# A change to a kernel

A Trainium2 kernel in raw Bass. Each change is traced through the code before it is run; then its result is given, and at the end why.

## The inputs

From the reference program:

~~~python
D_MODEL = 1024
BATCH = 1
SEQ = 256
DEPTH = 1
DEC_BATCH = 8
DEC_SEQ = 1
PAST_LEN = 2048
PAGE_SIZE = 128
MIX_W = D_MODEL
CONV_W = MIX_W // 2
CONV_GROUPS = 4
CONV_K = 3
RET_W = MIX_W // 2
RET_HEADS = 4
RET_HD = RET_W // RET_HEADS
RET_CHUNK = 128
ROPE_BASE = 10000.0
PROJ_W = 3 * CONV_W + 4 * RET_W
N_EXPERTS = 32
TOP_K = 4
D_FF = D_MODEL
SWIGLU_LIMIT = 7.0
SWIGLU_ALPHA = 1.702
EXPERT_BLOCK = 128
RMS_EPS = 1e-6
GN_EPS = 1e-5
kernel_name = "hymba_conv_retention_moe_step"
_drawn_inputs = setup_inputs
def setup_inputs(seed: int = 0) -> dict:
    key = jax.random.key(seed)
    ks = jax.random.split(key, 20)
    f32 = jnp.float32
    nrm = lambda k, s, sc: jax.random.normal(k, s, f32) * sc
    return {
        "x_prompt": nrm(ks[0], (BATCH, SEQ, D_MODEL), 1.0),
        "x_sample": nrm(ks[1], (DEC_BATCH, DEC_SEQ, D_MODEL), 1.0),
        "state_conv": nrm(ks[2], (DEPTH, DEC_BATCH, CONV_K - 1, CONV_W), 1.0),
        "state_ret": nrm(ks[3], (DEPTH, DEC_BATCH, RET_HEADS, RET_HD, RET_HD), 0.5),
        "norm_mix": 1.0 + nrm(ks[4], (DEPTH, D_MODEL), 0.02),
        "w_in": nrm(ks[5], (DEPTH, D_MODEL, PROJ_W), D_MODEL ** -0.5),
        "conv_w": nrm(ks[6], (DEPTH, CONV_K, CONV_W), CONV_K ** -0.5),
        "ret_norm": 1.0 + nrm(ks[7], (DEPTH, RET_W), 0.02),
        "w_out": nrm(ks[8], (DEPTH, MIX_W, D_MODEL), MIX_W ** -0.5),
        "norm_ffn": 1.0 + nrm(ks[9], (DEPTH, D_MODEL), 0.02),
        "w_router": nrm(ks[10], (DEPTH, D_MODEL, N_EXPERTS), D_MODEL ** -0.5),
        "b_router": nrm(ks[11], (DEPTH, N_EXPERTS), 0.01),
        "w_up": nrm(ks[12], (DEPTH, N_EXPERTS, D_MODEL, 2 * D_FF), D_MODEL ** -0.5),
        "b_up": nrm(ks[13], (DEPTH, N_EXPERTS, 2 * D_FF), 0.01),
        "w_down": nrm(ks[14], (DEPTH, N_EXPERTS, D_FF, D_MODEL), D_FF ** -0.5),
        "b_down": nrm(ks[15], (DEPTH, N_EXPERTS, D_MODEL), 0.01),
        "norm_final": 1.0 + nrm(ks[16], (D_MODEL,), 0.02),
    }
def setup_inputs(seed=0):
    import zlib
    import numpy as np
    out = dict(_drawn_inputs(seed))
    spreads = {}
    factors = {'ret_norm': 4.154, 'b_router': 2.799, 'b_up': 8.0, 'b_down': 22.117, 'norm_final': 8.176}
    for name, (base, spread) in spreads.items():
        noise = np.random.default_rng([zlib.crc32(name.encode()), seed]).standard_normal(out[name].shape)
        drawn = base * np.exp(spread * noise) if base else spread * noise
        out[name] = __import__('jax').numpy.asarray(drawn.astype(out[name].dtype))
    for name, factor in factors.items():
        out[name] = (out[name] * factor).astype(out[name].dtype)
    return out
~~~

## The kernel

This version passes the check below. Parts that the changes do not touch are left out, as marked.

~~~python
from contextlib import ExitStack
import concourse.bass as bass
from concourse import mybir
F32 = mybir.dt.float32
BF16 = mybir.dt.bfloat16
I32 = mybir.dt.int32
U32 = mybir.dt.uint32
ALU = mybir.AluOpType
ACT = mybir.ActivationFunctionType
AX = mybir.AxisListType
P = 128
D = 1024
SEQ = 256
NS = 8
T = SEQ + NS
CT = 3
CONV_W = 512
HEADS = 4
HD = 128
CHUNK = 128
PROJ = 7 * 512
E = 32
TOP = 4
FF = 1024
KT = D // P
CAP = 64
OVER = -(-T // CAP)
# ... lines 28 to 31 left out
W = 256
UC = 4
DC = 2
CPR = UC + DC
FIRST = CPR
RING = 9
TOK = [(0, 128), (128, 128), (256, NS)]
XC, GB, GC, Q, K, V, G = range(7)
ORDER = [K, Q, V, GC, XC, G, GB]
def hybrid_layer(nc, x_prompt, x_sample, state_conv, state_ret, norm_mix, w_in, conv_w, ret_norm, w_out,
                 norm_ffn, w_router, b_router, w_up, b_up, w_down, b_down, norm_final,
# ... lines 43 to 50 stand in the diff
                return ctx.enter_context(nc.sbuf_tensor(name, shape, dt))
            return sb
# ... lines 53 to 60 stand in the diff
        x_tok = sb("x_tok", [P, CT, D])
        h_tok = sb("h_tok", [P, CT, D])
        vec = sb("vec", [P, 104])
        pick = sb("pick", [P, CT, CAP])
        pick_b = sb("pick_b", [P, CT, CAP], BF16)
# ... lines 66 to 68 left out
        bias_up = sb("bias_up", [P, E, 2, KT])
        counts = sb("counts", [P, E], I32)
        most = sb("most", [P, 1], I32)
        bank = top.enter_context(nc.psum_tensor("bank", [P, 8, 512], F32))
        xn = ring_b[:, 2, 0:CT * D].rearrange("p (c d) -> p c d", c=CT)
# ... lines 74 to 76 left out
        landed = [sem(f"landed{s}") for s in range(RING)]
        slots_in = sem("slots_in")
        pick_ready = sem("pick_ready")
        out_done = sem("out_done")
        stream = [("u", 0, j) for j in range(UC)]
        for n in range(1, E):
# ... lines 83 to 93 stand in the diff
            def carve(pair, *shape):
                size = int(np.prod(shape))
                view = ring_b[:, pair, carved[pair]:carved[pair] + size]
                carved[pair] += size
                if len(shape) == 2:
                    return view.rearrange("p (a b) -> p a b", a=shape[0])
                return view.rearrange("p (a b c) -> p a b c", a=shape[0], b=shape[1])
            w_ring = ring_b[:, 2, :].rearrange("p (s k w) -> p s k w", s=2, k=KT)
            xnt = carve(0, KT, T)
            kr = carve(0, HEADS, T)
            rope = carve(0, 2, T)
# ... lines 105 to 116 stand in the diff
            u_pad = sb("u_pad", [P, HEADS, SEQ + 2])
            packed = sb("packed", [P, 3, NS * HEADS])
            u_s = sb("u_s", [P, HEADS, NS])
            k_tok = sb("k_tok", [P, 2, HEADS, HD])
            small = sb("small", [P, 16])
            state = ring_a[:, 5, :].rearrange("p (d e) -> p d e", e=HD)
            outer = ring_a[:, 4, :].rearrange("p (d e) -> p d e", e=HD)
# ... lines 124 to 126 left out
            v_part = h_tok[:, 1, 64:64 + HD]
            o_part = h_tok[:, 1, 192:192 + HD]
# ... lines 129 to 135 stand in the diff
            UPPER, MEAN, ONES, DECAY = 0, 1, 2, 3
            TOKEN_BANK = ((2, 3, 4), (5, 6, 4))
            decay = square[:, DECAY:DECAY + HEADS, :]
# ... lines 139 to 141 left out
            rows_in = sem("rows_in")
# ... lines 143 to 149 left out
            x_scaled = sem("x_scaled")
            rows_t = sem("rows_t")
            vec_ready = sem("vec_ready")
            xnt_psum = sem("xnt_psum")
# ... lines 154 to 187 left out
            lg_psum = sem("lg_psum")
# ... lines 189 to 203 left out
            lg_copied = sem("lg_copied")
            scale_ready = sem("scale_ready")
# ... lines 206 to 212 stand in the diff
            idxf = rt[:, 228:228 + CT * TOP].rearrange("p (c k) -> p c k", c=CT)
            gsum = rt[:, 252:252 + CT]
            mask = rt[:, 256:256 + CT * E].rearrange("p (c e) -> p c e", c=CT)
            ONEH = CT * TOP * E
            onehot = qr[:, :, :].rearrange("p h n -> p (h n)")[:, 0:ONEH].rearrange("p (c k e) -> p c k e", c=CT, k=TOP)
            prod = vt[:, :, :].rearrange("p h n -> p (h n)")[:, 0:ONEH].rearrange("p (c k e) -> p c k e", c=CT, k=TOP)
            idx8 = sb("idx8", [P, CT, 8], U32)
            b_up_sb = ring_a[0:E, 3, 0:2 * FF]
# ... lines 221 to 225 left out
            def mix_src(j):
                if j < 2 * len(ORDER):
                    at = ORDER[j // 2] * 512 + j % 2 * W
                    return w_in_v[:, :, at:at + W]
                j -= 2 * len(ORDER)
                return w_out_v[:, :, j * W:(j + 1) * W]
            def store_states(sp):
# ... lines 233 to 237 left out
                sp.dma_start(conv_prompt[0, 0], nc_rows[0:2, :]).then_inc(out_done, 16)
                sp.dma_start(conv_sample[0, :, 1, :], nc_rows[2:2 + NS, :]).then_inc(out_done, 16)
            @block.sync
            def _(sp):
                sp.dma_start(x_tok[:, 0, :], x_prompt[0, 0:P]).then_inc(x_in[0], 16)
                sp.dma_start(ident[:], c_square[:, 0, :]).then_inc(ident_in, 16)
# ... lines 244 to 246 left out
                sp.dma_start(rows[0:8, :], norm_mix.rearrange("a (k p) -> (a k) p", p=P)).then_inc(rows_in, 16)
                sp.dma_start(rows[8:12, :], ret_norm.rearrange("a (k p) -> (a k) p", p=P)).then_inc(rows_in, 16)
# ... lines 249 to 255 stand in the diff
                sp.dma_start(zeta[:], c_xi[:, HEADS, 0:HEADS]).then_inc(const_in, 16)
                sp.dma_start(route[:], c_route).then_inc(const_in, 16)
# ... lines 258 to 263 left out
                sp.dma_start(b_up_sb, b_up[0]).then_inc(bu_in, 16)
                sp.dma_start(conv_sample[0, :, 0, :], state_conv[0, :, 1, :]).then_inc(out_done, 16)
                for j in range(2, 2 * len(ORDER) + 4):
# ... lines 267 to 271 left out
                    if j >= 5:
# ... lines 273 to 279 left out
                        if j % 2 and k < 5:
                            sp.dma_start(ring_a[:, k, :], chunk_src(stream[k])).then_inc(landed[k], 16)
# ... lines 282 to 287 stand in the diff
                pool.memset(x_tok[:, 2, :], 0.0).then_inc(x_zero, 1)
                pool.memset(minus_half[:], -0.5).then_inc(g_chain, 1)
# ... lines 290 to 296 left out
                def scale(summed, at):
                    for c, (t0, n) in enumerate(TOK):
                        pool.wait_ge(summed, c + 1)
                        root(small[0:n, at + 3 + c:at + 4 + c], small[0:n, at + c:at + c + 1], RMS_EPS, n).then_inc(scale_ready, 1)
# ... lines 301 to 307 left out
            def _(pe):
                def turn(out, in_, n):
                    return pe.transpose(out, in_, ident[0:n, 0:n])
                pe.wait_ge(ident_in, 16)
                for k in range(KT):
                    for c, (t0, n) in enumerate(TOK):
                        if k == 0:
                            pe.wait_ge(x_scaled, c + 1)
# ... lines 316 to 323 stand in the diff
                        mm = turn(bank[:, k, t0:t0 + n], h_tok[0:n, c, k * P:(k + 1) * P], n)
                    mm.then_inc(xnt_psum, 1)
                def project(j):
                    for m in range(4):
                        i = 4 * j + m
                        slot = i // 2 % 2
                        if m % 2 == 0:
                            pe.wait_ge(win[slot], 16 * (i // 4 + 1))
# ... lines 332 to 337 left out
                        for k in range(KT):
                            mm = pe.matmul(bank[:, i % 4, 0:T], w_ring[:, slot, k, m % 2 * P:(m % 2 + 1) * P],
                                           xnt[:, k, :], start=(k == 0), stop=(k == KT - 1))
# ... lines 341 to 345 left out
                pe.wait_ge(const_in, 16 * 5)
                pe.wait_ge(xnt_ready, KT)
# ... lines 348 to 355 stand in the diff
                pe.wait_ge(k_rot, 1)
                pe.wait_ge(proj_out, 12)
                pe.wait_ge(q_rot, 1)
                pe.wait_ge(s_packed, 3)
                for a in range(3):
                    mm = turn(bank[0:HEADS * NS, 7, a * HD:(a + 1) * HD], packed[:, a, :], P)
                mm.then_inc(s_tok_psum, 1)
                pe.wait_ge(bu_ready, 1)
                for b, (src, c) in enumerate(((kr, 0), (kr, 1), (vt, 0), (vt, 1))):
                    if b == 3:
                        pe.wait_ge(s_tok, 1)
                    for h in range(HEADS):
                        mm = turn(bank[:, 4 + b, h * HD:(h + 1) * HD], src[:, h, c * P:(c + 1) * P], P)
# ... lines 369 to 371 left out
                for c in range(2):
                    for h in range(HEADS):
                        at = slice(c * CHUNK, (c + 1) * CHUNK)
                        mm = pe.matmul(bank[:, 6 + c, h * P:(h + 1) * P], kr[:, h, at], qr[:, h, at],
# ... lines 376 to 379 left out
                for c in range(2):
                    for h in range(HEADS):
                        mm = pe.matmul(bank[:, 6 + c, h * P:(h + 1) * P], k_tok[:, c, h, :], v_tok[:, c, h, :],
# ... lines 383 to 404 left out
                for h in range(HEADS):
                    pe.matmul(bank[:, 4 + h, 0:T], square[:, MEAN, :], tmp[:, h, :],
                              start=True, stop=True).then_inc(mean_psum, 1)
                next(last)
                for h in range(HEADS):
                    pe.wait_ge(dev_ready, h + 1)
                    pe.matmul(bank[:, 4 + h, 0:T], square[:, MEAN, :], vt[:, h, :],
# ... lines 412 to 414 left out
                for m in range(4):
                    mm = turn(bank[0:2 + NS, 4, m * P:(m + 1) * P], nc_t[:, m, :], P)
# ... lines 417 to 420 left out
                def by_token(m):
# ... lines 422 to 425 left out
                    for c, (t0, n) in enumerate(TOK):
                        turn(bank[0:n, TOKEN_BANK[m // 4][c], (m % 4) * P:(m % 4 + 1) * P], xnt[:, m, t0:t0 + n],
# ... lines 428 to 430 left out
                    pe.matmul(bank[0:E, 7, 0:T], w_rt[:, m, :], xnt[:, m, :], start=(m == 0),
                              stop=(m == KT - 1)).then_inc(lg_psum, 1)
                for m in range(KT):
                    slot = m // 2 % 2
                    if m % 2 == 0:
                        pe.wait_ge(win[slot], 16 * (len(ORDER) + m // 4 + 1))
# ... lines 437 to 440 left out
                    for k in (4, 5, 6, 7, 0, 1, 2, 3):
                        for c, (t0, n) in enumerate(TOK) if k == 0 else ():
                            pe.matmul(bank[:, m % 2, t0:t0 + n], x_tok[0:n, c, m * P:(m + 1) * P], ident[0:n, 0:n],
# ... lines 444 to 449 left out
                        mm = pe.matmul(bank[:, m % 2, 0:T], w_ring[:, slot, k, m % 2 * P:(m % 2 + 1) * P],
# ... lines 451 to 454 left out
                by_token(KT - 1)
                pe.wait_ge(lg_copied, 1)
                for c, (t0, n) in enumerate(TOK):
                    mm = turn(bank[0:n, 0, c * E:(c + 1) * E], lg_rows[:, t0:t0 + n], E)
                mm.then_inc(lg_psum, 1)
# ... lines 460 to 462 left out
                pe.matmul(bank[:, 3, 0:CT * E], square[:, UPPER, :], flat, start=True, stop=False)
                for b in range(1, CT):
                    mm = pe.matmul(bank[:, 3, b * E:CT * E], square[:, ONES, :], flat[:, 0:(CT - b) * E],
                                   start=False, stop=(b == CT - 1))
                mm.then_inc(rank_psum, 1)
                for c in range(CT):
                    mm = pe.matmul(bank[:, 4, 0:E], square[:, ONES, :], mask[:, c, :],
# ... lines 470 to 472 left out
            def _(act):
# ... lines 474 to 478 left out
                for c, (t0, n) in enumerate(TOK):
                    act.wait_ge(x_in[c], 16)
                    if c:
                        act.wait_ge(ssq_done, c)
# ... lines 483 to 490 stand in the diff
                    act.wait_ge(xnt_psum, k + 1)
                    nc.scalar.activation(xnt[:, k, :], bank[:, k, 0:T], ACT.Copy,
                                         scale=vec[:, k:k + 1]).then_inc(xnt_ready, 1)
                def out(j, dst, fn=ACT.Copy):
# ... lines 495 to 497 left out
                out(0, kr)
                act.wait_ge(bu_psum, 1)
                nc.scalar.activation(bias_up[:].rearrange("p e h j -> p (h j) e"),
                                     bank[:, 6, :].rearrange("p (j e) -> p j e", e=E), ACT.Copy).then_inc(bu_ready, 1)
                out(1, qr)
                out(2, vt)
                act.wait_ge(s_tok_psum, 1)
                nc.scalar.activation(sample32, bank[0:HEADS * NS, 7, 0:3 * HD].rearrange("p (a d) -> p a d", a=3),
                                     ACT.Copy).then_inc(s_tok, 1)
# ... lines 507 to 510 left out
                for b, dst in ((0, k_tok), (1, k_tok), (2, v_tok), (3, v_tok)):
                    act.wait_ge(kv_tok_psum, b + 1)
                    for h in range(HEADS):
                        ins = nc.scalar.activation(dst[:, b % 2, h, :], bank[:, 4 + b, h * HD:(h + 1) * HD], ACT.Copy,
# ... lines 515 to 518 left out
                for c in range(2):
                    act.wait_ge(o_psum, c + 1)
                    nc.scalar.activation(tmp[:, :, c * P:(c + 1) * P],
                                         bank[:, 4 + c, :].rearrange("p (h n) -> p h n", h=HEADS),
                                         ACT.Copy).then_inc(o_ready, 1)
# ... lines 524 to 532 left out
                nc.scalar.activation(nc_rows, bank[0:2 + NS, 4, :], ACT.Copy).then_inc(ncv_rows, 1)
                def squares(half):
                    for c, (t0, n) in enumerate(TOK):
                        act.wait_ge(ht_psum1, 3 * (4 * half + 3) + c + 1)
                        i = CT * half + c
                        if i:
                            act.wait_ge(ssq2, i)
                        at = (6, 9)[half] + c
                        nc.scalar.activation(junk[0:n, 0:2, :], bank[0:n, TOKEN_BANK[half][c], :]
                                             .rearrange("p (a b) -> p a b", a=2), ACT.Square, scale=D ** -0.5,
                                             accum_out=small[0:n, at:at + 1]).then_inc(ssq2, 1)
                for m in range(KT):
                    act.wait_ge(wo_psum, m + 1)
                    nc.scalar.activation(xnt[:, m, :], bank[:, m % 2, 0:T], ACT.Copy).then_inc(wo_out, 1)
# ... lines 547 to 550 left out
                act.wait_ge(lg_psum, KT)
                nc.scalar.activation(lg_rows, bank[0:E, 7, 0:T], ACT.Copy).then_inc(lg_copied, 1)
# ... lines 553 to 556 left out
                for c, (t0, n) in enumerate(TOK):
                    act.wait_ge(h_ready, CT + c + 1)
                    if c == 0:
                        act.wait_ge(wo_psum, KT)
                    nc.scalar.activation(xn[0:n, c, :], h_tok[0:n, c, :], ACT.Copy,
# ... lines 562 to 567 left out
            def _(dve):
# ... lines 569 to 604 left out
                tt(q_xi, qr[:, :, CHUNK:2 * CHUNK], xi[:], ALU.mult).then_inc(q_rot, 1)
# ... lines 606 to 667 left out
                for h in range(HEADS):
                    ts(sg[:, h, :], sg[:, h, :], vec[:, 8 + h:9 + h], None, ALU.mult).then_inc(v_chain, 1)
# ... lines 670 to 691 left out
                for half in range(2):
                    for c, (t0, n) in enumerate(TOK):
                        dve.wait_ge(ht_psum1, 3 * (4 * half + 3) + c + 1)
                        dve.wait_ge(ssq2, CT * half + c + 1)
                        nc.vector.tensor_copy(h_tok[0:n, c, half * 512:(half + 1) * 512],
                                              bank[0:n, TOKEN_BANK[half][c], :]).then_inc(h_ready, 1)
                dve.wait_ge(scale_ready, CT + 1)
                dve.wait_ge(lg_psum, KT + 1)
# ... lines 700 to 709 left out
                tt(gate, top, top8[:, :, 0:1].broadcast_to([P, CT, TOP]), ALU.subtract).then_inc(top_ready, 1)
# ... lines 711 to 728 left out
                tt(pick[:], slots[:, 0:CAP].rearrange("p (a s) -> p a s", a=1).broadcast_to([P, CT, CAP]),
                   rankm[:, :, 0:1].broadcast_to([P, CT, CAP]), ALU.is_equal).then_inc(pick_ready, 1)
# ... lines 731 to 735 left out
                link(nc.vector.tensor_reduce(most[:], counts[:], AX.X, ALU.max))
                link(tt(prod.rearrange("p c k e -> p (c k) e"), onehot.rearrange("p c k e -> p (c k) e"),
                        gate.rearrange("p c (k a) -> p (c k) a", a=1).broadcast_to(each), ALU.mult))
                link(nc.vector.tensor_reduce(gates[:], prod.rearrange("p c k e -> p c e k"), AX.X, ALU.add))
        with ExitStack() as ph:
            sb = make(ph)
            xg = sb("xg", [P, 512])
            xs = sb("xs", [P, 2, KT, CAP])
            h_rows = sb("h_rows", [P, FF])
            hb = sb("hb", [P, 2, KT, CAP])
            sig = sb("sig", [P, KT, CAP])
            av = sb("av", [P, KT, CAP])
# ... lines 748 to 752 left out
            b_down_sb = g_fin[0:E, :]
            rest = [ring_b[:, 2, CT * D:4 * FF], h_rows[:], ring_b[:, 2, CT * D:4 * FF]]
            st = sb("st", [P, 16])
            weighted = [h_rows[:, 0:512], h_rows[:, 512:1024], xg[0:NS, :]]
            rest_ready = [sem(f"rest_ready{c}") for c in range(CT)]
            second = [sem(f"second{c}") for c in range(CT)]
            split_done = sem("split_done")
            mm_done = sem("mm_done")
            xg_psum = sem("xg_psum")
# ... lines 762 to 784 left out
            bd_in = sem("bd_in")
            gf_in = sem("gf_in")
            last_in = [sem(f"last_in{p}") for p in range(2)]
# ... lines 788 to 797 left out
            stored = sem("stored")
            block = ph.enter_context(nc.Block())
# ... lines 800 to 815 stand in the diff
                k = eng.alloc_register(f"rounds_{eng.engine.name}")
                eng.reg_mov(k, 0)
                with eng.If(greatest > CAP):
                    with eng.Fori(1, OVER) as r:
                        if at_round is not None:
                            at_round(r)
                        with eng.Fori(0, E) as e:
                            count = eng.value_load(counts[0:1, bass.ds(e, 1)], min_val=0, max_val=T)
                            with eng.If(count > r * CAP):
                                body(e, eng.snap(k, min_val=0, max_val=E * OVER))
                                eng.reg_add(k, k, 1)
                    if after is not None:
                        after(eng.snap(k, min_val=0, max_val=E * OVER))
# ... lines 829 to 855 stand in the diff
                    sp.wait_ge(fin_rows, c + 1)
                    sp.dma_start(y_prompt[0, c * P:(c + 1) * P, :], h_tok[:, c, :]).then_inc(stored, 16)
# ... lines 858 to 861 left out
                sp.wait_ge(out_done, 16 * 3)
# ... lines 863 to 878 left out
            def _(pe):
                def gather(n):
# ... lines 881 to 889 left out
                    else:
                        if isinstance(n, int) and n == 2:
                            pe.wait_ge(split_done, CT)
                        parts = [(pick_b[:, c, :], xn_p[:, c, a, :]) for c in range(2) for a in range(3)]
                        parts.append((pick_b[0:64 + NS, 2, :], xn_s[0:64 + NS, :]))
                    for i, (marks, rows) in enumerate(parts):
                        for half in range(2):
                            mm = pe.matmul(bank[half * CAP:(half + 1) * CAP, X, :], marks, rows[:, half * 512:(half + 1) * 512],
                                           start=(i == 0), stop=(i == len(parts) - 1))
                    mm.then_inc(xg_psum, 1)
# ... lines 900 to 907 stand in the diff
                    pe.wait_ge(xs_ready, gathered)
                    if not (isinstance(n, int) and n == 0):
                        pe.wait_ge(spread_copied, n)
                    for c, (t0, m) in enumerate(TOK):
                        mm = pe.transpose(bank[:, X, t0:t0 + m], gated_pick[0:m, c, :], ident[0:m, 0:m])
                    mm.then_inc(spread_psum, 1)
                def up(n, j, src):
# ... lines 915 to 921 stand in the diff
                def turn_h(n):
                    pe.wait_ge(h_copied, 2 * n + 2)
                    if not (isinstance(n, int) and n == 0):
                        pe.wait_ge(biased, n)
                    for j in range(KT):
                        mm = pe.transpose(bank[:, HT + j // 4, j % 4 * P:(j % 4 + 1) * P], h_rows[:, j * P:(j + 1) * P],
                                          ident[:])
                    mm.then_inc(ht_psum, 1)
                def down(i, src):
                    for k in range(2):
                        for half in range(2):
                            mm = pe.matmul(bank[half * CAP:(half + 1) * CAP, Y, :], av[:, 2 * i + k, :],
                                           src[:, k * D + half * 512:k * D + (half + 1) * 512],
                                           start=(i == 0 and k == 0), stop=(i == KT // 2 - 1 and k == 1))
                    return mm
                def part(s, j):
                    return ring(s)[:, j % 2 * 2 * FF:(j % 2 + 1) * 2 * FF]
                def combine(n, c):
# ... lines 940 to 958 left out
                    for half in range(2):
                        at = slice(half * CAP, (half + 1) * CAP)
                        mm = pe.matmul(bank[0:m, at_bank + half, :], spread[at, n % 2 if isinstance(n, int) else 0, t0:t0 + m],
                                       y_rows[at, :], start=True, stop=True)
                    mm.then_inc(comb_psum, 1)
                def down_last(p, j, src):
                    for half in range(2):
                        mm = pe.matmul(bank[half * CAP:(half + 1) * CAP, YL[p], 0:256], av[:, j, :],
                                       src[:, j * 512 + half * 256:j * 512 + (half + 1) * 256],
                                       start=(j == 0), stop=(j == KT - 1))
                    return mm
                def combine_last(p, c):
# ... lines 971 to 976 left out
                    for half in range(2):
                        at = slice(half * CAP, (half + 1) * CAP)
                        mm = pe.matmul(bank[0:m, CL[i % 2] + half, 0:256], spread[at, (E - 1) % 2, t0:t0 + m],
                                       y_rows[at, p * 256:(p + 1) * 256], start=True, stop=True)
                    mm.then_inc(comb_psum, 1)
                def bias(c):
                    t0, m = TOK[c]
                    if c == 0:
                        pe.wait_ge(gt_ready, 1)
                        pe.wait_ge(bd_in, 16)
                    else:
                        pe.wait_ge(comb_added, c)
                    for half in range(2):
                        mm = pe.matmul(bank[0:m, C + half, :], gt[:, t0:t0 + m], b_down_sb[:, half * 512:(half + 1) * 512],
                                       start=True, stop=True)
                    mm.then_inc(comb_psum, 1)
                def ups(n):
                    pe.wait_ge(xs_ready, n + 1)
                    if n:
                        pe.wait_ge(h_copied, 2 * n)
# ... lines 997 to 1003 stand in the diff
                        if j == 0 and n == 1:
# ... lines 1005 to 1011 left out
                        if j == 2 and n == 0:
                            for c, (t0, m) in enumerate(TOK):
                                mm = pe.transpose(bank[0:E, C, t0:t0 + m], gates[0:m, c, :], ident[0:m, 0:m])
# ... lines 1015 to 1020 left out
                def downs(n):
                    pe.wait_ge(act_ready, n + 1)
                    if n:
                        pe.wait_ge(y_copied, n)
# ... lines 1025 to 1031 stand in the diff
                        if i == 0 and n < E - 1:
                            turn_h(n + 1)
                def downs_last():
                    pe.wait_ge(act_ready, E)
# ... lines 1036 to 1042 stand in the diff
                            mm = down_last(p, j, ring(s))
                            if j == KT - 1:
                                mm.then_inc(mm_done, 1)
# ... lines 1046 to 1063 left out
                def overflow(e, k):
# ... lines 1065 to 1069 left out
                    for j in range(UC):
                        pe.wait_ge(landed[j], k * 16 + landings(j) + 16)
                        up(n, 2 * j, part(j, 0))
                        up(n, 2 * j + 1, part(j, 1)).then_inc(mm_done, 1)
                    turn_h(n)
                    pe.wait_ge(act_ready, n + 1)
                    for i in range(DC):
                        pe.wait_ge(landed[UC + i], k * 16 + landings(UC + i) + 16)
                        down(2 * i, part(UC + i, 0))
                        down(2 * i + 1, part(UC + i, 1)).then_inc(mm_done, 1)
# ... lines 1080 to 1083 left out
            def _(act):
                def gather_out(n):
                    act.wait_ge(xg_psum, n + 1)
                    if not (isinstance(n, int) and n == 0):
                        act.wait_ge(xt_psum, n)
                    nc.scalar.activation(xg[:], bank[:, X, :], ACT.Copy).then_inc(xg_copied, 1)
                def spread_out(n):
# ... lines 1091 to 1093 left out
                    nc.scalar.activation(spread[:, n % 2 if isinstance(n, int) else 0, :], bank[:, X, 0:T],
                                         ACT.Copy).then_inc(spread_copied, 1)
                def h_out(n):
                    act.wait_ge(mm_done, ups_done(n))
# ... lines 1098 to 1104 stand in the diff
                    if not (isinstance(n, int) and n == 0):
                        act.wait_ge(act_ready, n)
                    nc.scalar.activation(sig[:], hb[:, 0], ACT.Sigmoid, scale=ALPHA).then_inc(sig_ready, 1)
                def y_out(n):
                    act.wait_ge(mm_done, downs_done(n))
                    act.wait_ge(comb_psum, CT + CT * n if isinstance(n, int) else 2 * CT + CT * n)
                    nc.scalar.activation(y_rows[:], bank[:, Y, :], ACT.Copy).then_inc(y_copied, 1)
                def y_out_last(p):
                    act.wait_ge(mm_done, place["d", E - 1, p] + 1)
                    if p == 0:
                        act.wait_ge(comb_psum, CT * E)
                    nc.scalar.activation(y_rows[:, p * 256:(p + 1) * 256], bank[:, YL[p], 0:256],
                                         ACT.Copy).then_inc(y_copied, 1)
# ... lines 1118 to 1122 left out
                def second_piece(c):
                    n = TOK[c][1]
                    act.wait_ge(rest_ready[c], 1)
                    nc.scalar.activation(piece(c, 1)[0:n], rest[c][0:n], ACT.Copy).then_inc(second[c], 1)
# ... lines 1127 to 1130 left out
                for n in range(E):
# ... lines 1132 to 1137 left out
                    if n == 0:
                        act.wait_ge(gt_psum, 1)
                        nc.scalar.activation(gt[:], bank[0:E, C, 0:T], ACT.Copy).then_inc(gt_ready, 1)
# ... lines 1141 to 1186 left out
            def _(dve):
                tt, ts, stt = nc.vector.tensor_tensor, nc.vector.tensor_scalar, nc.vector.scalar_tensor_tensor
                def at(e):
                    return slice(e, e + 1) if isinstance(e, int) else bass.ds(e, 1)
                def mark(n, e):
                    dve.wait_ge(xg_psum, n)
                    marks = pick if isinstance(n, int) and n < 2 else pick_b
                    tt(marks[:], slots[:, 0:CAP].rearrange("p (a s) -> p a s", a=1).broadcast_to([P, CT, CAP]),
                       rankm[:, :, e].broadcast_to([P, CT, CAP]), ALU.is_equal).then_inc(pick_ready, 1)
# ... lines 1196 to 1203 left out
                def x_out(n):
                    dve.wait_ge(xt_psum, n + 1)
                    if not (isinstance(n, int) and n < 2):
                        dve.wait_ge(mm_done, ups_done(n - 2) if isinstance(n, int) else LAST)
# ... lines 1208 to 1222 left out
                def activate(n, used):
# ... lines 1224 to 1229 left out
                    if used is not None:
                        dve.wait_ge(mm_done, used)
# ... lines 1232 to 1240 left out
                def remainder(c):
                    n = TOK[c][1]
                    if c == 2:
                        dve.wait_ge(split_done, 1)
                    tt(rest[c][0:n], xn[0:n, c, :], piece(c, 0)[0:n], ALU.subtract).then_inc(rest_ready[c], 1)
                def third_piece(c):
# ... lines 1247 to 1249 left out
                    tt(piece(c, 2)[0:n], rest[c][0:n], piece(c, 1)[0:n], ALU.subtract).then_inc(split_done, 1)
# ... lines 1251 to 1293 left out
                def next_ranks(r):
                    ts(rankm[:], rankm[:], -float(CAP), None, ALU.add).then_inc(ranks_moved, 1)
# ... lines 1296 to 1321 left out
def shape_constants():
# ... lines 1323 to 1332 left out
    xi = np.zeros((P, HEADS + 1, CHUNK), f)
# ... lines 1334 to 1337 left out
    half = HD // 2
    inv = (f(10000.0) ** (-np.arange(half, dtype=f) / f(half))).astype(f)
    at = np.concatenate([np.arange(SEQ), np.full(NS, 2048)]).astype(f)
# ... lines 1341 to 1358 left out
def build(nc, inputs):
# ... lines 1360 to 1362 left out
    for name, a in [(n, inputs[n]) for n in _INS] + list(consts.items()):
        a = np.ascontiguousarray(a)
        arrays[f"in_{name}"] = a
        args.append(nc.dram_tensor(f"in_{name}", a.shape, mybir.dt.from_np(a.dtype), kind="ExternalInput").ap())
# ... lines 1367 to 1376 left out
~~~

## The check

Each version is built for the chip and then run in the instruction-level simulator with its race detector on. The run must end, and the outputs must be finite and agree with the reference within bounds. A version can fail by a data race, a semaphore race, a deadlock, NaN or inf, wrong values, a read of memory that it has not written, or a refusal by the build. The simulator fills memory that was never written with NaN and refuses most reads of bytes that still belong to an earlier tile. The race detector takes semaphore waits and drains, with what follows from them, as order. Queue order serves between TensorE's matmuls and transposes, except in the row-tile case below; on another engine it does not order a compute instruction's write after an earlier compute instruction's read, whatever the distance. It also counts as data races, when nothing orders them, two engines on one PSUM bank and 32-partition quadrant, reads included; two matmuls from different row tiles of one tiling mode into one bank and quadrant; and two Pool instructions in which different Q7 cores both read or both write the same 16 partitions, the cores being counted from each operand's start partition. A wait on an engine's compute instruction covers its earlier compute instructions. Most reads of SBUF or PSUM bytes last written under another tensor's name are refused, padding included.

## Change 1, to the kernel above

~~~diff
--- before.py
+++ after.py
@@ -43,8 +43,8 @@
                  c_square, c_rope, c_xi, c_route, c_slots, gammas,
                  y_prompt, y_sample, conv_prompt, ret_prompt, conv_sample, ret_sample):
     import numpy as np
-    w_up_v = w_up[0].rearrange("e (c p k) n -> e c p (k n)", p=P, k=2)
-    w_down_v = w_down[0].rearrange("e (c p k) n -> e c p (k n)", p=P, k=4)
+    w_up_v = w_up[0].rearrange("e (c p k) n -> e c p (k n)", p=P, k=4)
+    w_down_v = w_down[0].rearrange("e (p k) n -> e p (k n)", p=P)
     with ExitStack() as top:
         def make(ctx):
             def sb(name, shape, dt=F32):
@@ -53,8 +53,8 @@
         def sem(name):
             return top.enter_context(nc.semaphore(name))
         sb = make(top)
-        ring_a = sb("ring_a", [P, FIRST, 4 * FF])
-        ring_b = sb("ring_b", [P, RING - FIRST, 4 * FF])
+        ring_all = sb("ring_all", [P, RING, 4 * FF])
+        ring_a, ring_b = ring_all[:, 0:FIRST, :], ring_all[:, FIRST:RING, :]
         ident = sb("ident", [P, P])
         slots = sb("slots", [P, P])
         minus_half = sb("minus_half", [P, 1])
@@ -83,11 +83,27 @@
             stream += [("u", n, j) for j in range(UC)] + [("d", n - 1, i) for i in range(DC)]
         stream += [("d", E - 1, i) for i in range(DC)]
         place = {chunk: s for s, chunk in enumerate(stream)}
+        LAST = len(stream)
+        paired = [s for s in range(RING + 1, LAST - 2, 2)]
+        def slot(s):
+            return s if s < RING else 0 if s == RING else 1 + (s - RING - 1) % (RING - 1)
+        uses, arrival = [0] * RING, []
+        for s in range(LAST):
+            if s - 1 in paired:
+                arrival.append(arrival[-1])
+            else:
+                uses[slot(s)] += 1
+                arrival.append((slot(s), 16 * uses[slot(s)]))
+        def chunk_rows(kind, e, j, n):
+            if kind == "u":
+                return w_up_v[e, j // 2][:, j % 2 * 4 * FF:(j % 2 + n) * 4 * FF]
+            return w_down_v[e][:, j * 4 * FF:(j + n) * 4 * FF]
         def chunk_src(chunk):
-            kind, e, j = chunk
-            return w_up_v[e, j] if kind == "u" else w_down_v[e, j]
+            return chunk_rows(*chunk, 1)
+        def pair_src(chunk):
+            return chunk_rows(*chunk, 2)
         def last_src(p, c):
-            return w_down[0, E - 1, c * 4 * P:(c + 1) * 4 * P, p * 512:(p + 1) * 512].rearrange("(p k) n -> p k n", k=4)
+            return w_down[0, E - 1].rearrange("(p k) n -> p k n", k=KT)[:, 4 * c:4 * c + 4, p * 512:(p + 1) * 512]
         with ExitStack() as ph:
             sb = make(ph)
             carved = [0, 0]
@@ -105,12 +121,12 @@
             w_rt = carve(0, KT, E)
             mix_in = carve(1, KT, T)
             v_tok = carve(1, 2, HEADS, HD)
-            square = carve(1, 7, P)
+            xi = carve(1, HEADS, CHUNK)
+            square = sb("square", [P, 7, P])
             qr = sb("qr", [P, HEADS, T])
             vt = sb("vt", [P, HEADS, T])
             sg = sb("sg", [P, HEADS, T])
             tmp = sb("tmp", [P, HEADS, T])
-            xi = sb("xi", [P, HEADS, CHUNK])
             zeta = sb("zeta", [P, HEADS])
             route = sb("route", [P, E + CT + 33])
             rows = sb("rows", [P, P])
@@ -129,7 +145,7 @@
             scores = h_tok[:, 2, :].rearrange("p (c h n) -> p c h n", c=2, h=HEADS)
             q_xi = h_tok[:, 0, 512:1024].rearrange("p (h n) -> p h n", h=HEADS)
             state1 = h_tok[:, 1, 512:1024].rearrange("p (h n) -> p h n", h=HEADS)
-            g_pairs = k_tok[0:4, 0, 0:2, :].rearrange("p h e -> p (h e)")
+            g_rows = k_tok[0:2, 0, :, :].rearrange("p h e -> p (h e)")
             nc_t = sb("nc_t", [P, HEADS, 2 + NS])
             nc_rows = v_tok[0:2 + NS, 0, :, :].rearrange("p h e -> p (h e)")
             b_rt = sb("b_rt", [P, E])
@@ -206,7 +222,7 @@
             eps_ready = sem("eps_ready")
             state1_out = sem("state1_out")
             state_out = sem("state_out")
-            rt = kr[:, :, :].rearrange("p h n -> p (h n)")
+            rt = qr[:, :, :].rearrange("p h n -> p (h n)")[:, CT * TOP * E:]
             logit = rt[:, 0:CT * E].rearrange("p (c e) -> p c e", c=CT)
             top8 = rt[:, 96:96 + CT * 8].rearrange("p (c e) -> p c e", c=CT)
             gate = rt[:, 216:216 + CT * TOP].rearrange("p (c k) -> p c k", c=CT)
@@ -249,7 +265,7 @@
                 sp.dma_start(rows[12:24, :], conv_w[0].rearrange("j (m p) -> (j m) p", p=P)).then_inc(rows_in, 16)
                 sp.dma_start(rows[24:88, :], state_conv[0].rearrange("b j (m p) -> (b j m) p", p=P)).then_inc(rows_in, 16)
                 sp.dma_start(rows[88:96, :], norm_ffn.rearrange("a (k p) -> (a k) p", p=P)).then_inc(rows_in, 16)
-                sp.dma_start(g_pairs, norm_ffn[0].rearrange("(c n) -> c n", c=4)).then_inc(rows_in, 16)
+                sp.dma_start(g_rows, norm_ffn[0].rearrange("(c n) -> c n", c=2)).then_inc(rows_in, 16)
                 sp.dma_start(square[:], c_square[:, 1:8, :]).then_inc(const_in, 16)
                 sp.dma_start(rope[:], c_rope).then_inc(const_in, 16)
                 sp.dma_start(xi[:], c_xi[:, 0:HEADS, :]).then_inc(const_in, 16)
@@ -282,6 +298,10 @@
                         elif j == 16:
                             sp.wait_ge(state_out, 16)
                             sp.dma_start(ring_a[:, 5, :], chunk_src(stream[5])).then_inc(landed[5], 16)
+                sp.wait_ge(lg_psum, KT)
+                sp.wait_ge(out_done, 16 * 3)
+                for s in range(FIRST, RING - 1):
+                    sp.dma_start(ring_b[:, s - FIRST, :], chunk_src(stream[s])).then_inc(landed[s], 16)
                 sp.wait_ge(state1_out, 16)
             @block.gpsimd
             def _(pool):
@@ -316,8 +336,8 @@
                         if k == 0 and c == 1:
                             pe.wait_ge(rows_in, 16 * 6)
                             turn(bank[:, 7, 0:96], rows[0:96, :], 96)
-                            for pair in range(2):
-                                mm = turn(bank[:, 7, 96 + 4 * pair:100 + 4 * pair], g_pairs[:, pair:2 * P - 1 + pair:2], 4)
+                            for r in range(4):
+                                mm = turn(bank[:, 7, 96 + 2 * r:98 + 2 * r], g_rows[:, r:4 * P - 3 + r:4], 2)
                             mm.then_inc(rows_t, 1)
                         if k == 7 and c == 0:
                             pe.wait_ge(vec_ready, 1)
@@ -348,8 +368,8 @@
                 run(0)
                 pe.wait_ge(bu_in, 16)
                 for j in range(2 * FF // P):
-                    at = j // 4 * 4 * P + j % 4
-                    mm = turn(bank[:, 6, j * E:(j + 1) * E], b_up_sb[:, at:at + 4 * P - 3:4], E)
+                    at = j // KT * FF + j % KT
+                    mm = turn(bank[:, 6, j * E:(j + 1) * E], b_up_sb[:, at:at + KT * P - KT + 1:KT], E)
                 mm.then_inc(bu_psum, 1)
                 run(1)
                 run(2)
@@ -483,8 +503,8 @@
                     nc.scalar.activation(junk[0:n], x_tok[0:n, c, :].rearrange("p (a b) -> p a b", a=4), ACT.Square,
                                          scale=D ** -0.5, accum_out=small[0:n, c:c + 1]).then_inc(ssq_done, 1)
                 act.wait_ge(rows_t, 1)
-                nc.scalar.activation(vec[:, 96:104].rearrange("p (c k) -> p k c", k=2),
-                                     bank[:, 7, 96:104].rearrange("p (k c) -> p k c", k=2), ACT.Copy)
+                nc.scalar.activation(vec[:, 96:104].rearrange("p (c k) -> p k c", k=4),
+                                     bank[:, 7, 96:104].rearrange("p (k c) -> p k c", k=4), ACT.Copy)
                 nc.scalar.activation(vec[:, 0:96], bank[:, 7, 0:96], ACT.Copy).then_inc(vec_ready, 1)
                 act.wait_ge(vec_ready, 1)
                 for k in range(KT):
@@ -800,16 +820,17 @@
             H, Y, X, HT, C = 0, 2, 3, 4, 6
             YL, CL = (Y, H), (C, HT)
             SUMS = CT * (E + 2)
-            LAST = E * CPR
             def ring(s):
-                r = s % RING
-                return ring_a[:, r, :] if r < FIRST else ring_b[:, r - FIRST, :]
+                return ring_all[:, slot(s), :]
+            def arrived(s):
+                r, count = arrival[s]
+                return landed[r], count
             def ups_done(n):
                 return place["u", n, UC - 1] + 1 if isinstance(n, int) else LAST + UC + (n - E) * CPR
             def downs_done(n):
                 return place["d", n, DC - 1] + 1 if isinstance(n, int) else LAST + CPR + (n - E) * CPR
             def landings(r):
-                return 16 * len(range(r, LAST, RING))
+                return 16 * uses[r]
             def greatest_load(eng):
                 return eng.value_load(most[0:1, 0:1], min_val=0, max_val=T)
             def each_overflow(eng, greatest, body, at_round=None, after=None):
@@ -829,27 +850,29 @@
                 return eng.snap(k, min_val=0, max_val=E * OVER)
             @block.sync
             def _(sp):
-                for s in range(FIRST, LAST):
-                    if s >= RING:
-                        sp.wait_ge(mm_done, s - RING + 1)
-                    if s >= LAST - 2:
-                        for c in range(2):
-                            sp.dma_start(ring(s)[:, c * 2 * FF:(c + 1) * 2 * FF].rearrange("p (k n) -> p k n", k=4),
-                                         last_src(s - LAST + 2, c)).then_inc(landed[s % RING] if c == 0 else last_in[s - LAST + 2], 16)
-                        continue
-                    if s == RING - 1:
-                        sp.wait_ge(xg_psum, 2)
-                        sp.wait_ge(split_done, CT)
-                    sp.dma_start(ring(s), chunk_src(stream[s])).then_inc(landed[s % RING], 16)
-                    if s == FIRST:
-                        sp.dma_start(b_down_sb, b_down[0]).then_inc(bd_in, 16)
+                sp.dma_start(b_down_sb, b_down[0]).then_inc(bd_in, 16)
+                sp.wait_ge(mm_done, 1)
+                sp.dma_start(ring(RING), chunk_src(stream[RING])).then_inc(landed[0], 16)
+                sp.wait_ge(xg_psum, 2)
+                sp.wait_ge(split_done, CT)
+                sp.dma_start(ring(RING - 1), chunk_src(stream[RING - 1])).then_inc(landed[RING - 1], 16)
+                for s in paired:
+                    r = slot(s)
+                    sp.wait_ge(mm_done, r + 2 if s < 2 * RING else s - RING + 3)
+                    sp.dma_start(ring_all[:, r:r + 2, :].rearrange("p a n -> p (a n)"), pair_src(stream[s])).then_inc(landed[r], 16)
                     if s == 2 * RING:
                         sp.dma_start(g_fin[:], norm_final.rearrange("(a d) -> a d", a=1)
                                      .partition_broadcast(P)[:, 0, :]).then_inc(gf_in, 16)
+                for p in range(2):
+                    s = LAST - 2 + p
+                    sp.wait_ge(mm_done, s - RING + 2)
+                    for c in range(2):
+                        sp.dma_start(ring(s)[:, c * 2 * FF:(c + 1) * 2 * FF].rearrange("p (k n) -> p k n", k=4),
+                                     last_src(p, c)).then_inc(last_in[p] if c else landed[slot(s)], 16)
                 def overflow(e, k):
                     sp.wait_ge(mm_done, k * CPR + LAST)
                     for j in range(CPR):
-                        sp.dma_start(ring(j), w_up_v[e, j] if j < UC else w_down_v[e, j - UC]).then_inc(landed[j], 16)
+                        sp.dma_start(ring(j), chunk_rows("u", e, j, 1) if j < UC else chunk_rows("d", e, j - UC, 1)).then_inc(landed[j], 16)
                 each_overflow(sp, greatest_load(sp), overflow)
                 for c in range(2):
                     sp.wait_ge(fin_ready, c + 1)
@@ -900,8 +923,7 @@
                 def turn_x(n):
                     pe.wait_ge(xg_copied, n + 1)
                     for j in range(4):
-                        at = j // 2 * 2 * P + j % 2
-                        mm = pe.transpose(bank[:, X, j * P:(j + 1) * P], xg[:, at:at + 2 * P - 1:2], ident[:])
+                        mm = pe.transpose(bank[:, X, j * P:(j + 1) * P], xg[:, j:j + 4 * P - 3:4], ident[:])
                     mm.then_inc(xt_psum, 1)
                 def turn_marks(n, gathered):
                     pe.wait_ge(marks_gated, n + 1)
@@ -915,7 +937,7 @@
                     x = xs[:, n % 2 if isinstance(n, int) else 0, j, :]
                     for b in range(2):
                         for half in range(2):
-                            mm = pe.matmul(bank[half * CAP:(half + 1) * CAP, H + b, :].rearrange("q (k p) -> q p k", k=4), x,
+                            mm = pe.matmul(bank[half * CAP:(half + 1) * CAP, H + b, :].rearrange("q (k p) -> q p k", k=KT), x,
                                            src[:, half * FF + b * 512:half * FF + (b + 1) * 512],
                                            start=(j == 0), stop=(j == KT - 1))
                     return mm
@@ -997,7 +1019,7 @@
                     for j in range(KT):
                         s = place["u", n, j // 2]
                         if j % 2 == 0:
-                            pe.wait_ge(landed[s % RING], 16 * (s // RING + 1))
+                            pe.wait_ge(*arrived(s))
                         mm = up(n, j, part(s, j))
                         if j % 2:
                             mm.then_inc(mm_done, 1)
@@ -1025,7 +1047,7 @@
                     for i in range(KT // 2):
                         s = place["d", n, i // 2]
                         if i % 2 == 0:
-                            pe.wait_ge(landed[s % RING], 16 * (s // RING + 1))
+                            pe.wait_ge(*arrived(s))
                         mm = down(i, part(s, i))
                         if i % 2:
                             mm.then_inc(mm_done, 1)
@@ -1036,7 +1058,7 @@
                     pe.wait_ge(y_copied, E - 1)
                     for p in range(2):
                         s = place["d", E - 1, p]
-                        pe.wait_ge(landed[s % RING], 16 * (s // RING + 1))
+                        pe.wait_ge(*arrived(s))
                         for j in range(KT):
                             if j == KT // 2:
                                 pe.wait_ge(last_in[p], 16)
@@ -1098,7 +1120,8 @@
                     if not (isinstance(n, int) and n == 0):
                         act.wait_ge(ht_psum, n)
                     for b in range(2):
-                        nc.scalar.activation(h_rows[:, b * 512:(b + 1) * 512], bank[:, H + b, :],
+                        nc.scalar.activation(h_rows[:].rearrange("q (j b p) -> q b j p", j=KT, b=2)[:, b],
+                                             bank[:, H + b, :].rearrange("q (j p) -> q j p", j=KT),
                                              ACT.Copy).then_inc(h_copied, 1)
                 def sigmoid(n):
                     act.wait_ge(clamped, n + 1)
~~~

### Trace

Step 1. Hunks in order.
- Views: `w_up_v` is [e, 2, P, 8192], `w_down_v` is [e, P, 8192].
- `ring_a` and `ring_b` become slices of one `ring_all`.
- `LAST`, `paired`, `slot`, `uses`, `arrival`, `chunk_rows`, `pair_src` and `last_src` are defined.
- `xi` is carved in pair 1; `square` gets its own tensor.
- `g_rows` [2, 512] replaces `g_pairs`; `rt` moves from `kr` to the tail of `qr`.
- SP loads slots 6 and 7 in phase 1, behind `lg_psum` and `out_done`.
- Gamma turns (bank 7, columns 96:104), bias turns (bank 6) and the `vec` copy change strides.
- `ring`, `arrived` and `landings` change; the SP stream issues pairs; overflow uses `chunk_rows`.
- `turn_x`, the `up` output view (k=8), the waits of `ups`, `downs` and `downs_last`, and the `h_out` view change.

Step 2. Contraction order of the up product. Chunk j holds rows d = (j//2)*512 + 4p + (j%2)*2 + {0,1}. For tile j, `part` picks a half, so d = (j//4)*512 + 4p + j%4. `turn_x` takes `xg[:, j:j+4*P-3:4]`; at j=3 that is 3, 7, ..., 511, with end bound 512, exactly inside. Half h of `xg` then gives d = h*512 + 4p + j, the same tile 4h+j.

Step 3. Does gamma follow? `g_rows[:, r:4*P-3+r:4]` gives 128 columns, turned to [128, 2] at 96+2r+c, holding d = c*512+4p+r. The copy reads `(k c)` and writes `(c k)` with k=4, landing at 96+4c+r. That is tile 4c+r. The identity is `ident[0:2, 0:2]`, and the six `rows_in` DMAs remain six.

Step 4. Order of the hidden axis. `up` writes through `"q (k p) -> q p k"`, k=8, p=64: source column 8u+k goes to bank column 64k+u, holding f = b*512+8u+k. `h_out` sends that to `h_rows` column 128k+64b+u. `turn_h` block k therefore has partition p=64b+u with f=8p+k. The output and input views are both [q, 8, 64]. `w_down_v` has f=8p+k, and `down(i)` reads rows 2i+k. Chunk i//2 and half i%2 start at row 4(i//2)+2(i%2)=2i, which matches.

Step 5. Bias: j=15 gives at=1024+7=1031 and end 1031+1017=2048; the elements are half 1, f=8p+7. `last_src(p, c)` takes rows 4c..4c+3 of 8p+k and 512 columns; `down_last` tile j reads `src[:, j*512...]`, so row j, in step with `av[:, j]`.

Step 6. Does the pairing cut the stream correctly? LAST = 4+31*6+2 = 192. Stream[8], [9] are d 0,0 and d 0,1. Pairs start at 10 = (u,2,0), then 12 = (u,2,2), 14 = (d,1,0); the pattern repeats by 6 and ends at 188 = (d,30,0). Each pair stays in one expert and one 8192-wide row. Slots: 10→1, 12→3, 14→5, 16→7, 18→1. Slot 7's pair ends in slot 8, within nine. Slots 5 and 6 are adjacent in `ring_all`, so the flat view is contiguous.

Step 7. Overwrite waits. s=9 enters slot 0 after `mm_done`≥1. s=10 needs chunks 1 and 2 read: r+2=3. s=14 needs 5 and 6: 7. s=16 needs 7 and 8: 9. s=18 needs 10 and 11: s-6=12. s=188 needs 180 and 181: 182. s=190 takes slot 5, last held by 182: 183; s=191 takes slot 6: 184. Each wait equals the needed count. The Trainium skill's TensorE page says matmuls complete in program order, so `mm_done` covers earlier reads.

Step 8. Landing counts. `arrival` gives s=9 (landed[0], 32), s=10 and 11 (landed[1], 32), s=18 (landed[1], 48), s=191 (landed[6], 32). Could two DMAs share a semaphore in flight? s=18 is issued only after PE passed the wait for 32 and used chunk 11, so no. The last loads increment `landed[slot(s)]` for c=0 and `last_in[p]` for c=1, matching `downs_last`. `landings(j)=16*uses[j]` is the true total for the overflow, where each round adds 16 per slot.

Step 9. Is SP stuck by moving chunk 9 before chunk 8? `mm_done`≥1 needs only chunk 0, resident from phase 1. `downs(0)` is the first user of slot 8, after `ups(1)`; the waits `xg_psum` 2 and `split_done` are those the old load used. `g_fin` still follows at s=18, now behind 12 instead of 10, so `b_down_sb` is overwritten no sooner.

Step 10. The new early loads. Slots 6 and 7 are pair 0 (`xnt`, `kr`, `rope`, `w_rt`) and pair 1 (`mix_in`, `v_tok`, `xi`). The eighth `lg_psum` comes from the matmul with `xnt[:, 7]`, in `by_token(KT - 1)` after all `w_out` matmuls; it covers PE's reads of `xnt`, `w_rt`, `mix_in`. `nc_rows` lies in `v_tok`; `out_done` 48 covers its two stores and the state copy, three in all. `xi` is read by DVE for `q_xi`, ahead of its `s_packed` copies, on which PE waits. `square` UPPER and ONES are read later, and it has left the ring. `rt` is used later too, and it has left `kr`. Where `junk` and `lg_rows` live is in left-out lines. No later printed wait of SP's peers needs these loads, and the w_ring loads were issued earlier.

Step 11. `rt` in `qr`: 1056-384=672 floats; the printed views end at 352, and `onehot` stays in 0:384. `qr`'s retention readers precede the logits, which wait on `lg_psum` KT+1. Rows 8.. of chunk 2 in `rt` hold data written under the same name, `qr`, and finite. Any view in lines 221-225 above 672 cannot be seen.

Step 12. Space. Pair 1 carves 2112+1024+512=3648 of 4096. Phase 1 gains 3584-2048=1536 bytes. The ring is 147456 bytes as before. Printed permanent tensors make about 176860, phase 1 about 30460, together about 207330 of about 212,800; the rest is in left-out lines, so the total cannot be closed.

Step 13. Names: `slot` is also assigned inside PE's nested functions, but those are local; `ring` and `arrived` read the outer function. `h_rows` is also `rest[1]`; its hand-over waits are unchanged, and `turn_h` waits for both `h_out` halves (2n+2).

Step 14. Nothing printed breaks. The riskiest access is the phase-1 load over pairs 0 and 1, closed by `sp.wait_ge(lg_psum, KT)` with `sp.wait_ge(out_done, 16 * 3)`. What doubt remains lies in unseen views and the space sum. The forecast is a pass.

Verdict before the run: it passes the check (chance of passing: 79 in 100).

### Result

The version passed the check. It also gave the right result on a Trainium2 chip.

## Why change 1 passed

A near version failed with a data race:

~~~text
RaceCondition: Single-core race (core 0)
WRITE(h_tok) without proper synchronization with prior op READ(h_tok) which is PE instruction #8, but this WRITE is only synchronized with PE instructions through #0.
Prior Instruction I-165 :  PE Matmult out=[dt.float32@bank_set+1792:[[4096, 128], [1, 8]]] in=[dt.float32@ident_set:[[128, 8], [1, 8]], dt.float32@h_tok_set+2432:[[3072, 8], [1, 128]]] start_tensor_calc=True stop_tensor_calc=True is_transpose=True tile_size=(32, 128) tile_position=(0, 0)  update:S[xnt_psum]++1
[cut]
~~~

From that version to this one:

~~~diff
--- before.py
+++ after.py
@@ -337,6 +337,6 @@
                             pe.wait_ge(rows_in, 16 * 6)
                             turn(bank[:, 7, 0:96], rows[0:96, :], 96)
-                            for k in range(4):
-                                mm = turn(bank[:, 7, 96 + 2 * k:98 + 2 * k], g_rows[:, k:4 * P - 3 + k:4], 2)
+                            for r in range(4):
+                                mm = turn(bank[:, 7, 96 + 2 * r:98 + 2 * r], g_rows[:, r:4 * P - 3 + r:4], 2)
                             mm.then_inc(rows_t, 1)
                         if k == 7 and c == 0:
~~~

The place most easily broken is the small gamma loop placed inside PE's `for k in range(KT)` / `for c, (t0, n) in enumerate(TOK)` nest. It runs at k=0, c=1. This version names its variable `r`, so the outer `k` stays 0. At c=2 the line `if k == 0:` still holds and `pe.wait_ge(x_scaled, c + 1)` waits for 3 before `h_tok[0:n, c, k * P:(k + 1) * P]` is read.

The near version wrote `for k in range(4)`. Python has one `k` in that function, so it was left at 3. The c=1 and c=2 turns then used k=3, and the c=2 wait was skipped. The message's operands fit: `bank_set+1792` is 3·512+256, and `h_tok_set+2432` is 2·1024+3·128. It is a turn of 8 tokens that read chunk 2 before anything ordered it against the write of `h_tok`. Bank 0 would also have missed its columns from 128 on (not run to that point).

The deciding rule is in the code: Python's loop-variable scope. The message shows the race that follows. The old kernel was protected by the name `pair`. The gamma strides themselves are right: column 96+2r+c goes to 96+4c+r, tile 4c+r.

The trace in hindsight. One sentence of step 10 is false as written: `ups(1)` waits in `pe.wait_ge(*arrived(s))` for chunks 6 and 7, which are these early loads, so "No later printed wait of SP's peers needs these loads" holds only for the first phase. The pairing and landing steps (6 to 8) recount correctly: 182 before s=188, 183 and 184 before the last two loads, 32 for chunk 191. Step 3 checked the strides, turns and DMA count of the gamma hunk but not which `k` the following `turn` and the `x_scaled` wait use. Step 13, on names, took up `slot` and `h_rows` and passed over the loop variable. So the place where the near version broke was never tested. The pass settles the doubts left by unprinted lines: the space sum of step 12, the homes of `junk` and `lg_rows` in step 10, and the views over `rt` in step 11. Step 13's unchanged hand-over waits rested partly on left-out lines.

To carry over. When a change rewrites a small loop nested inside a Python loop that issues instructions, check that its variable does not reuse the outer one, since later operands and guarded waits such as `if k == 0:` would silently change.
